# A change to a kernel

A Trainium2 kernel in Tile. Each change is traced through the code before it is run; then its result is given, and at the end why.

## The inputs

From the reference program:

~~~python
D_MODEL = 1024
BATCH = 1
SEQ = 1024
DEPTH = 1
RET_HEADS = 4
RET_QK_DIM = 32
RET_V_DIM = 64
RET_CHUNK = 128
RET_QK_WIDTH = RET_HEADS * RET_QK_DIM
RET_V_WIDTH = RET_HEADS * RET_V_DIM
ROPE_BASE = 10000.0
GMLP_GROUPS = 4
GMLP_GROUP_CH = 64
GMLP_WIDTH = GMLP_GROUPS * GMLP_GROUP_CH
GMLP_CHUNK = 128
CONV_WIDTH = 256
CONV_K = 3
N_BRANCH = 3
BRANCH_WIDTH = 256
GATE_RANK = 128
IN_SPLITS = [RET_QK_WIDTH, RET_QK_WIDTH, RET_V_WIDTH, RET_V_WIDTH,
             GMLP_WIDTH, GMLP_WIDTH,
             CONV_WIDTH, CONV_WIDTH, CONV_WIDTH,
             N_BRANCH * GATE_RANK]
IN_WIDTH = sum(IN_SPLITS)
N_EXPERTS = 32
TOP_K = 4
D_FF = 256
SWIGLU_LIMIT = 7.0
SWIGLU_ALPHA = 1.702
MOE_BLOCK = 512
DEEPNORM_ALPHA = (2.0 * DEPTH) ** 0.25
DEEPNORM_BETA = (8.0 * DEPTH) ** -0.25
LN_EPS = 1e-5
kernel_name = "hybrid_retention_gmlp_shortconv_moe_deepnorm"
_first_inputs = setup_inputs
_narrow_inputs = setup_inputs
~~~

The reference program's inputs, by name, type and shape:

~~~text
x: float32 [1, 1024, 1024]
c: float32 [1, 1024]
positions: int32 [1, 1024]
w_ada: float32 [1, 1024, 6144]
b_ada: float32 [1, 6144]
w_in: float32 [1, 1024, 2432]
gmlp_ln_g: float32 [1, 256]
gmlp_ln_b: float32 [1, 256]
w_spatial: float32 [1, 4, 128, 128]
b_spatial: float32 [1, 4, 128]
conv_w: float32 [1, 3, 256]
w_branch: float32 [1, 3, 256, 1024]
w_gate_up: float32 [1, 3, 128, 1024]
b_gate: float32 [1, 3, 1024]
w_out: float32 [1, 1024, 1024]
ln1_g: float32 [1, 1024]
ln1_b: float32 [1, 1024]
w_router: float32 [1, 1024, 32]
b_router: float32 [1, 32]
w_gu: float32 [1, 32, 1024, 512]
b_gu: float32 [1, 32, 512]
w_down: float32 [1, 32, 256, 1024]
b_down: float32 [1, 32, 1024]
ln2_g: float32 [1, 1024]
ln2_b: float32 [1, 1024]
~~~

## The kernel

This version passes the check below. Parts that the changes do not touch are left out, as marked.

~~~python
import math
from contextlib import ExitStack
import concourse.bass as bass
import concourse.tile as tile
from concourse import mybir
F32 = mybir.dt.float32
F32R = mybir.dt.float32r
I32 = mybir.dt.int32
U32 = mybir.dt.uint32
AF = mybir.ActivationFunctionType
ALU = mybir.AluOpType
AX = mybir.AxisListType
# ... lines 13 to 15 left out
D = 1024
S = 1024
NT = S // P
KC = D // P
E = 32
F = 256
# ... lines 22 to 28 left out
ORDER = [0, 1, 2] + [j for m in range(3, 12) for j in (6 + 2 * m, m, 7 + 2 * m)] + [30, 31]
# ... lines 30 to 79 left out
class Ring:
    def __init__(self, slots, order=None):
        self.slots = slots
        self.order = order or (lambda i: i % len(slots))
        self.loads, self.tiles, self.user = [], [], {}
# ... lines 85 to 90 left out
    def fill(self):
        while self.issued < (len(self.loads) if self.limit is None else min(len(self.loads), self.limit)):
            i = self.order(self.issued)
# ... lines 94 to 116 left out
    def allow(self, n):
        self.limit = n
        self.fill()
def body(ctx, tc, A, out, offs, dbg=None):
    nc = tc.nc
    V, G, SC, PE, SY = nc.vector, nc.gpsimd, nc.scalar, nc.tensor, nc.sync
    dbg = dbg or {}
    keep = ctx.enter_context(tc.tile_pool(name="keep", bufs=1))
    rawp = ctx.enter_context(tc.tile_pool(name="rawp", bufs=1))
    sm = ctx.enter_context(tc.tile_pool(name="sm", bufs=2))
    ps = ctx.enter_context(tc.tile_pool(name="ps", bufs=1, space=PSUM))
    dr = ctx.enter_context(tc.tile_pool(name="dr", bufs=1, space=DRAM))
    bigp = ctx.enter_context(tc.tile_pool(name="bigp", bufs=1))
    ph = ctx.enter_context(tc.tile_pool(name="ph", bufs=1))
    def right_pool(name):
        st = ctx.enter_context(ExitStack())
        return st, st.enter_context(tc.tile_pool(name=name, bufs=1, side="right", reuse_waits="tile"))
# ... lines 134 to 137 left out
    def bank(i=None):
        if i is None:
            i = avail.pop(0)
            avail.append(i)
        return ps.tile([P, 512], F32, tag=f"b{i}", name="bank")
# ... lines 143 to 154 left out
    SLOTS = dict(x=["w5", "w6", "w7"], o=["w8", "w9", "big"], xT=["r0", "r1"],
                 gu=["u6", "u7", "w0", "w1", "w2", "w3", "u14", "u15", "u0", "u1", "u2", "u3", "u4", "u5", "u8", "u9"],
                 aT=["t2"] * 3, bgu=["acc"] * 2, dn=["r2", "r3", "dn0", "dn1"], gt=["gt"], sg=["sg"], up=["up"],
                 tt=["tt"])
    COUNT = dict(t2=3, acc=2, gt=2, sg=2, up=2, tt=9)
    mb = [None]
    turn = {}
    def slot(kind, shape, dt=F32):
# ... lines 163 to 165 left out
        pool = keep if kind == "tt" else bigp if tag == "big" else mb[0] if kind in ("gt", "sg", "up") or tag[:2] == "dn" else ph
# ... lines 167 to 171 left out
    h2_d = dr.tile([S + P, D], F32, name="h2_d")
# ... lines 173 to 176 left out
    def split(src, hi, lo, eng=V):
        SC.copy(hi, src)
        eng.tensor_tensor(lo, src, hi.bitcast(F32), op=ALU.subtract)
    def mm3(o, lh, ll, rh, rl, first, last):
        PE.matmul(o, lh, rh, start=first, stop=False)
# ... lines 182 to 188 left out
    blk = lambda i: slice(i * P, (i + 1) * P)
    cc = keep.tile([P, KC], F32, name="cc")
    SY.dma_start(cc, A["c"].rearrange("o (k p) -> p (o k)", p=P))
    ce = keep.tile([P, A["ce"].shape[1]], F32, name="ce")
# ... lines 193 to 198 left out
    toki = keep.tile([P, NT], I32, name="toki")
    def ada_pair(sl, q):
        def f(t):
            for a in range(2):
                c0 = a * D + sl * 256
                SY.dma_start(
                    t.rearrange("p (k a f) -> p k a f", k=2, a=2)[:, :, a, :],
                    A["w_ada"][q * 256:(q + 1) * 256, c0:c0 + 256].rearrange("(k p) f -> p k f", p=P))
# ... lines 207 to 211 left out
    def x_load(t):
        return lambda r: SY.dma_start(r, A["x"][blk(t), :])
# ... lines 214 to 224 left out
    def add_ada():
        if todo:
            ring.add(ada_load(*todo.pop(0)))
# ... lines 228 to 243 left out
    ring.allow(4)
# ... lines 245 to 257 left out
    ring.allow(None)
    csg = keep.tile([P, KC], F32, name="csg")
    SC.activation(csg, cc, AF.Sigmoid)
    cact = keep.tile([P, KC], F32, name="cact")
    V.tensor_mul(cact, cc, csg)
    ada_acc = {}
    def ada_unit(cg, q, on_pe=None):
# ... lines 265 to 268 left out
        for k in range(2):
            kk = q * 2 + k
            if on_pe is not None and k:
                for j in range(4):
                    PE.matmul(on_pe[:, j:j + 1], w[:, k, blk(j)], cact[:, kk:kk + 1], start=(kk == 1 and j == 0), stop=False)
# ... lines 274 to 278 left out
    adaT = keep.tile([P, 16], F32, name="adaT")
    def ada_cols(sl, pa, first):
        for j in range(4):
            PE.matmul(pa[:, j:j + 1], ada_acc["c", sl][:, blk(j)], ones[:, 0:1], start=first, stop=(first or j == 3))
# ... lines 283 to 287 left out
    def ada_late_cols(cg):
        b = bank()
        for j in range(4):
            PE.matmul(b[:, j:j + 1], ada_acc[cg][:, blk(j)], ones[:, 0:1], start=True, stop=True)
        V.tensor_scalar(adaL[:, 4 * cg - 16:4 * cg - 12], b[:, 0:4], 0.0 if cg in (6, 7) else 1.0, None, op0=ALU.add)
    def ada_late_rows():
# ... lines 294 to 296 left out
        G.dma_start(ada_d.rearrange("(j p) -> j p", p=P), late_r)
    hT = {(k, hf): halves(unit(hf * 8 + k)) for k in range(KC) for hf in range(2)}
    hb = {}
    def h_T(k, hf):
        b = hb[k, hf] = bank()
        for j in range(4):
            PE.transpose(b[:, blk(j)], xt[4 * hf + j][:, blk(k)], ident)
    def h_evac(k, hf, eng):
        b, full = hb.pop((k, hf)), t2("full")
        hi, lo = hT[k, hf]
# ... lines 307 to 310 left out
        SC.copy(hi, full)
        G.tensor_tensor(lo, full, hi.bitcast(F32), op=ALU.subtract)
# ... lines 313 to 324 left out
    def ada_next():
        if len(row_due) > 1:
            ada_late_cols(row_due.pop(0))
            row_due.pop(0)
# ... lines 329 to 336 left out
    def proj_tok(b, g, t, ks, c0, n):
        hf, ts = t // 4, blk(t % 4)
        for k in ks:
            w = wch[g, k]
            mm3(b[:, :n], hT[k, hf][0][:, ts], hT[k, hf][1][:, ts], w[:, 0, c0:c0 + n], w[:, 1, c0:c0 + n],
                k == 0, k == KC - 1)
    def proj_T(b, g, c0, hf, ks):
        for k in ks:
            w = wch[g, k]
            mm3(b, w[:, 0, c0:c0 + P], w[:, 1, c0:c0 + P], hT[k, hf][0], hT[k, hf][1], k == 0, k == KC - 1)
# ... lines 347 to 373 left out
    ret, on = {}, {}
# ... lines 375 to 392 left out
    def ret_O(t):
        r = ret.pop(t)
# ... lines 395 to 397 left out
        for h in range(H):
            PE.matmul(op[:, h * 64:(h + 1) * 64], r["sc"][:, blk(h)], r["v"][:, h * 64:(h + 1) * 64],
# ... lines 400 to 440 left out
    def gate_in(t, b):
        sg = sgs[:, t, :]
        SC.activation(sg, b[:, :256], AF.Sigmoid)
        SC.copy(gu[:, t, :], b[:, 256:512])
        V.tensor_mul(sg, b[:, :256], sg)
# ... lines 446 to 452 left out
        on[t] = o_
    def r_out(t):
        tp = bank()
        for j in range(2):
            PE.transpose(tp[:, blk(j)], on[t][:, blk(j)], ident)
        rT = pr.tile([P, 256], F32, tag="bTs", name="rT", bufs=2)
        SC.copy(rT, tp[:, :256])
        G.dma_start(bT_d[0:2, :, blk(t)].rearrange("b p s -> p b s"), rT.rearrange("p (b s) -> p b s", b=2))
    pa = bank()
    acc = [bank(i) for i in range(5)]
    def first_step(op, a):
# ... lines 464 to 487 left out
        elif op == "W":
            w_unit(0, sl, G)
# ... lines 490 to 502 left out
    for i in range(5, 24):
# ... lines 504 to 519 left out
        if t == 7 and g < 2:
            w_unit(g + 1, 1)
            w_unit(g + 1, 2, G if g else V)
# ... lines 523 to 555 left out
        if i == 18:
            wsT = pr.tile([P, 512], F32, name="wsT")
            tp = bank()
            for q in range(4):
                PE.transpose(tp[:, blk(q)], wsr[:, q, :], ident)
# ... lines 561 to 575 left out
    def gmlp_z():
        for g in range(4):
            zb = bank()
            PE.matmul(zb, wsT[:, blk(g)], gvn[:, :, g * 64:(g + 1) * 64], start=True, stop=True)
# ... lines 580 to 582 left out
    def gmlp_T(ts):
        for t in ts:
            tp = bank()
            for j in range(2):
                PE.transpose(tp[:, blk(j)], gu[:, t, blk(j)], ident)
            sT = pr.tile([P, 256], F32, tag="bTs", name="sT", bufs=2)
            SC.copy(sT, tp[:, :256])
            G.dma_start(bT_d[2:4, :, blk(t)].rearrange("b p s -> p b s"), sT.rearrange("p (b s) -> p b s", b=2))
    def conv(j, ccs, z):
# ... lines 592 to 596 left out
        G.dma_start(bT_d[4 + j], ccs)
# ... lines 598 to 600 left out
    def wb_load(d, i):
        def f(r):
            r3 = r[:, :384].rearrange("p (j f) -> p j f", f=P)
            SY.dma_start(r3[:, 0:2, :], A["w_branch"][i, :, blk(d)].rearrange("(k p) f -> p k f", p=P))
            SY.dma_start(r3[:, 2, :], A["w_gate_up"][i, :, blk(d)])
# ... lines 606 to 630 left out
    for n, (kind, g, c0, j, hf) in enumerate(steps):
# ... lines 632 to 660 left out
        if n == 11:
            w_unit(g + 1, 2, G)
            w_unit(g + 1, 3, G)
# ... lines 664 to 695 left out
    py_stack, py = right_pool("py")
# ... lines 697 to 705 left out
    for d in range(1, KC):
        for i in range(3):
            ring.add(wb_load(d, i))
    for k in range(KC):
        ring.add(lambda r, k=k: SY.dma_start(r, A["w_out"][blk(k), :]))
# ... lines 711 to 714 left out
    def expert_load(s, q):
        def f(r):
            if s not in regs:
                ids = dyn["early"] if s < EARLY else dyn["slot"]
                regs[s] = SY.value_load(ids[0:1, s:s + 1], min_val=0, max_val=E - 1)
            e = bass.ds(regs[s], 1)
            if q < 4:
                SY.dma_start(r.rearrange("p (k f) -> p k f", k=2),
                             A["w_gu"][e, q * 256:(q + 1) * 256, :].rearrange("o (k p) f -> p (o k) f", p=P))
            else:
                SY.dma_start(r, A["w_down"][e, blk(q - 4), :].rearrange("o p f -> p (o f)"))
        return f
    vecs = py.tile([32, P], F32, name="vecs")
    wr = py.tile([P, KC, E], F32, name="wr")
    csv = pg.tile([P, 2, E], F32, name="csv")
    wrg = pg.tile([P, KC, E], F32, name="wrg")
    red = py.tile([P, 2, E], F32, name="red")
    vT = py.tile([P, 32], F32, name="vT")
    def router_weights():
# ... lines 734 to 739 left out
        V.tensor_mul(wrg, wr, vT[:, 0:8, None].to_broadcast([P, KC, E]))
        V.tensor_mul(wr, wr, vT[:, 8:16, None].to_broadcast([P, KC, E]))
# ... lines 742 to 749 left out
    def spare_rows():
# ... lines 751 to 753 left out
        G.memset(zero, 0.0)
        for dst in (h2_d, y_d):
# ... lines 756 to 759 left out
    def wo_fold():
        r = ring.get()
        G.tensor_mul(r, r, G1)
# ... lines 763 to 778 left out
    for d in range(KC):
# ... lines 780 to 783 left out
        for hf in range(2):
            hs = half_of(hf)
            acc = None
            for i in range(3):
# ... lines 788 to 791 left out
                for kk in range(2):
                    j = 2 * i + kk
                    mm3(yb, wb[:, 0, blk(kk)], wb[:, 1, blk(kk)], bT[j, hf][0], bT[j, hf][1], kk == 0, kk == 1)
                sg = t2("sg")
                SC.activation(sg, gb, AF.Sigmoid, bias=bgT[:, i * 8 + d:i * 8 + d + 1])
                if i == 0:
                    acc = py.tile([P, 512], F32, tag="macc", name="macc", bufs=2)
                    V.tensor_mul(acc, yb, sg)
                else:
                    V.tensor_mul(sg, yb, sg)
                    V.tensor_add(acc, acc, sg)
                if d == 0 and hf == 0:
                    bT_unit(i, 1)
                if hf == 1 and d + 1 < KC:
                    wb_unit(d + 1, i, G if d == 4 else V)
                if d == 1 and hf == 0 and i == 0:
                    SY.dma_start(G1, bcast(ada_d, D))
                    for j, src in enumerate((A["ln1_g"], A["ln1_b"], ada_d[2048:3072], ada_d[1024:2048])):
                        SY.dma_start(vecs[8 * j:8 * j + 8], src.rearrange("(j p) -> j p", p=P))
                    SY.dma_start(wr, A["w_router"].rearrange("(k p) e -> p k e", p=P))
                if d == 2 and hf == 0 and i == 0:
                    spare_rows()
                if d == 4 and hf == 0 and i == 0:
                    router_weights()
                if d == 4 and hf == 1 and i == 0:
                    router_rows()
                if d == 7:
                    if hf == 0 or i < 2:
                        wo_fold()
                    if hf == 1 and i > 0:
                        wo_split()
            split(acc, *mg[d, hf])
    py_stack.close()
    pw_stack, pw = right_pool("pw")
    BP = pw.tile([P, D], F32, name="BP")
    r3 = rtile(3)
    GP, g2 = r3[:, :D], [r3[:, D:D + 512], r3[:, D + 512:]]
    AG = pw.tile([P, D], F32, name="AG")
    tg = pw.tile([P, D], F32, tag="h2", name="tg", bufs=2)
    tb = pw.tile([P, D], F32, tag="h2", name="tb", bufs=2)
    bd = [ph.tile([P, 512], F32, tag="acc", name="bdh", bufs=2) for _ in range(2)]
    def w_loads():
        SY.dma_start(GP, bcast(ada_d, D, 2048))
        SY.dma_start(tg, bcast(A["ln1_g"], D))
        SY.dma_start(tb, bcast(A["ln1_b"], D))
        SY.dma_start(BP, bcast(ada_d, D, 1024))
        for hf in range(2):
            for j in range(3):
                SY.dma_start(bd[hf][E * j:E * j + E], A["b_down"][:, half_of(hf)])
            SY.dma_start(g2[hf][:3 * E], bcast(ada_d, 512, 3072 + hf * 512, 3 * E))
        SY.dma_start(toki, A["tok"])
    def w_consts():
        SC.mul(AG, tg, ALPHA)
        for hf in range(2):
            h = half_of(hf)
            tbg = t2("tbg")
            G.tensor_mul(tbg, tb[:, h], GP[:, h])
            G.tensor_add(BP[:, h], BP[:, h], tbg)
        for hf in range(2):
            G.tensor_mul(bd[hf][:3 * E], bd[hf][:3 * E], g2[hf][:3 * E])
        G.tensor_mul(GP, GP, tg)
    def b_sum(hf):
        b_ = bd[hf][:3 * E]
        V.scalar_tensor_tensor(b_, tb[:3 * E, half_of(hf)], ALPHA, b_, op0=ALU.mult, op1=ALU.add)
    def b_split(hf):
        h, b_ = half_of(hf), bd[hf][:3 * E]
        SC.copy(bd3[:3 * E, h], b_)
        V.tensor_sub(bd3[E:2 * E, h], b_[E:2 * E], bd3[E:2 * E, h].bitcast(F32))
    cnts = [keep.tile([P, E], F32, name=f"cnt{t}") for t in range(NT + 1)]
# ... lines 861 to 866 stand in the diff
    def mix_mm(b, t, hf, ks):
        for k in ks:
            m = mg[k, t // 4]
            mm3(b, m[0][:, blk(t % 4)], m[1][:, blk(t % 4)], wo[k][hf][0], wo[k][hf][1], k == 0, k == KC - 1)
    def ln_half(t, hf, b):
        if hf == 0:
            tk[t] = dict(x=ring.get(), st=sm.tile([P, 2, 6], F32, name="stt"), xT=[None, None])
        x, st = tk[t]["x"], tk[t]["st"]
        V.scalar_tensor_tensor(x[:, half_of(hf)], x[:, half_of(hf)], ALPHA, b, op0=ALU.mult, op1=ALU.add)
        V.bn_stats(st[:, hf, :], x[:, half_of(hf)])
    def stats(t):
        mv = sm.tile([P, 2], F32, name="mv")
        V.bn_aggr(mv, tk[t]["st"].rearrange("p a b -> p (a b)"))
        q = sm.tile([P, 3], F32, name="q", bufs=3)
        V.tensor_scalar(q[:, 0:1], mv[:, 1:2], EPS, None, op0=ALU.add)
        SC.activation(q[:, 0:1], q[:, 0:1], AF.Sqrt)
        V.tensor_scalar(q[:, 1:2], mv[:, 0:1], -1.0, None, op0=ALU.mult)
        V.reciprocal(q[:, 0:1], q[:, 0:1])
        V.tensor_mul(q[:, 2:3], q[:, 0:1], q[:, 1:2])
        tk[t]["q"] = q
    def x_raw_T(t, hf):
        b = bank()
        for j in range(4):
            PE.transpose(b[:, blk(j)], tk[t]["x"][:, blk(hf * 4 + j)], ident)
        xt = t2("xt")
        SC.copy(xt, b)
        tk[t]["xT"][hf] = xt
    def norm(t):
        x, q = tk[t]["x"], tk[t]["q"]
        SC.activation(x, x, AF.Identity, bias=q[:, 2:3], scale=q[:, 0:1])
    def h2_mul(t):
        h2 = pw.tile([P, D], F32, tag="h2", name="h2", bufs=2)
        (G if t in (1, 2) else V).tensor_mul(h2, tk[t]["x"], GP)
        tk[t]["h2"] = h2
    def h2_out(t):
        h2 = tk[t]["h2"]
        G.tensor_add(h2, h2, BP)
        SY.dma_start(h2_d[blk(t + 1), :], h2)
    def y_scale(t):
        G.tensor_mul(tk[t]["x"], tk[t]["x"], AG)
    def logits(t, ks):
        if 0 in ks:
            tk[t]["lb"] = bank()
        lb = tk[t]["lb"]
        for k in ks:
            PE.matmul(lb[:, :E], tk[t]["xT"][k // 4][:, blk(k % 4)], wrg[:, k, :], start=(k == 0), stop=(k == KC - 1))
    def route(t):
        lb, q = tk[t].pop("lb"), tk[t]["q"]
        lgt = sm.tile([P, E], F32, name="lgt")
        V.scalar_tensor_tensor(lgt, csv[:, 0, :], q[:, 1:2], lb[:, :E], op0=ALU.mult, op1=ALU.add)
        V.scalar_tensor_tensor(lgt, lgt, q[:, 0:1], csv[:, 1, :], op0=ALU.mult, op1=ALU.add)
        m8 = sm.tile([P, 8], F32, name="m8")
        V.max(m8, lgt)
        i8 = sm.tile([P, 8], U32, name="i8")
        V.max_index(i8, m8, lgt)
        ef = sm.tile([P, 4], F32, name="ef")
        V.tensor_copy(ef, i8[:, :4])
        nm = sm.tile([P, 1], F32, name="nm")
        V.tensor_scalar(nm, m8[:, 0:1], -1.0, None, op0=ALU.mult)
        oh = pw.tile([P, TOPK, E], F32, name="oh", bufs=2)
        V.tensor_tensor(oh, cst("iota_e")[:, None, :].to_broadcast([P, TOPK, E]),
                        ef[:, :, None].to_broadcast([P, TOPK, E]), op=ALU.is_equal)
        M = sm.tile([P, E], F32, name="M")
# ... lines 930 to 945 left out
            route_pair(t)
        oh, wk = tk[t]["oh"], tk[t]["pair"].bitcast(F32)[:, :, 1]
        wd = pw.tile([P, TOPK, E], F32, name="wd", bufs=2)
        V.tensor_mul(wd, oh, wk[:, :, None].to_broadcast([P, TOPK, E]))
        W = sm.tile([P, E], F32, name="W")
        V.tensor_reduce(W, wd.rearrange("p k e -> p e k"), axis=AX.X, op=ALU.add)
        W3 = pw.tile([P, 3 * E], F32R, name="W3", bufs=3)
        V.tensor_copy(W3[:, 0:2 * E].rearrange("p (a e) -> p a e", a=2), W[:, None, :].to_broadcast([P, 2, E]))
        V.tensor_sub(W3[:, 2 * E:], W, W3[:, 0:E].bitcast(F32))
        tk[t]["W3"] = W3
    def places_mm(t):
        pb = bank()
        PE.matmul(pb[:, 0:E], cst("before"), tk[t]["M"], start=True, stop=True)
        PE.matmul(pb[:, E:2 * E], ones, tk[t]["M"], start=True, stop=True)
        tk[t]["pb"] = pb
    def places(t):
        d_ = tk[t]
        pb = d_.pop("pb")
        pos = sm.tile([P, E], F32, name="pos")
        V.tensor_add(pos, pb[:, 0:E], cnts[t])
        V.tensor_add(cnts[t + 1], cnts[t], pb[:, E:2 * E])
        if t == CLOSE - 1:
            V.tensor_tensor(cnts[CLOSE], cnts[CLOSE], dyn["pad"], op=ALU.max)
        d_["pos"] = pos
    def choose():
        key = sm.tile([P, E], F32, name="ckey")
        V.scalar_tensor_tensor(key, cnts[EARLY], 32.0, cst("iota_e"), op0=ALU.mult, op1=ALU.subtract)
        m8 = sm.tile([P, 8], F32, name="m8")
        V.max(m8, key)
        i8 = sm.tile([P, 8], U32, name="i8")
        V.max_index(i8, m8, key)
        early = keep.tile([P, 2 * EARLY], I32, name="early")
        V.tensor_copy(early[:, :EARLY], i8[:, :EARLY])
        ef = sm.tile([P, 4], F32, name="ef")
        V.tensor_copy(ef[:, :EARLY], i8[:, :EARLY])
        V.tensor_scalar(early[:, EARLY:], ef[:, :EARLY], 8.0, None, op0=ALU.mult)
        dyn["early"] = early
        sel = sm.tile([P, EARLY, E], F32, name="sel")
        V.tensor_tensor(sel, key[:, None, :].to_broadcast([P, EARLY, E]),
                        m8[:, :EARLY, None].to_broadcast([P, EARLY, E]), op=ALU.is_equal)
        R2e = keep.tile([2 * E, EARLY], F32R, name="R2e")
        V.tensor_scalar(R2e, ef[:2 * E, :EARLY], cst("expert")[:2 * E], None, op0=ALU.is_equal)
        pad = keep.tile([P, E], F32, name="pad")
        V.tensor_scalar(pad, sel[:, 0, :], 256.0, None, op0=ALU.mult)
        V.scalar_tensor_tensor(pad, sel[:, 1, :], 128.0, pad, op0=ALU.mult, op1=ALU.add)
        bonus = keep.tile([P, E], F32, name="bonus")
        V.scalar_tensor_tensor(bonus, sel[:, 2, :], 64.0, pad, op0=ALU.mult, op1=ALU.add)
        dyn.update(pad=pad, bonus=bonus, R2e=R2e)
    def row_of(t):
        d_ = tk[t]
        oh = pw.tile([P, TOPK, E], F32, tag="wd", name="at", bufs=2)
        V.tensor_mul(oh, d_["oh"], d_["pos"][:, None, :].to_broadcast([P, TOPK, E]))
        pk = sm.tile([P, TOPK], I32, name="pk")
        with nc.allow_low_precision(reason="whole numbers"):
            V.tensor_reduce(pk, oh, axis=AX.X, op=ALU.add)
        pb2 = sm.tile([P, TOPK], I32, name="pb2")
        V.tensor_scalar(pb2, pk, 7, None, op0=ALU.logical_shift_right)
        V.tensor_scalar(pk, pk, 127, None, op0=ALU.bitwise_and)
        pf = sm.tile([P, TOPK], F32, name="pf")
        V.scalar_tensor_tensor(pf, pk, 256.0, pb2, op0=ALU.mult, op1=ALU.add)
        idx = sm.tile([P, TOPK], I32, name="idx")
        V.scalar_tensor_tensor(idx, d_["ef"], 8.0, pf, op0=ALU.mult, op1=ALU.add)
# ... lines 1008 to 1014 stand in the diff
                tc.declare_no_dep(s_.ins, o_.ins, reason="other rows of the table")
            scat.append(s_)
    def W_T(t):
        WT = bank()
        PE.transpose(WT[:3 * E, :P], tk[t]["W3"].bitcast(F32), ident)
        W3T = sm.tile([3 * E, P], F32R, name="W3T", bufs=3)
        SC.copy(W3T, WT[:3 * E, :P])
        tk[t]["W3T"] = W3T
    def y_mm(t):
        tk[t]["yb"] = []
        for hf in range(2):
            b = bank()
            PE.matmul(b, tk[t]["W3T"], bd3[:3 * E, half_of(hf)], start=True, stop=True)
            tk[t]["yb"].append(b)
    def y_add(t):
        x = tk[t]["x"]
        for hf in range(2):
            V.tensor_add(x[:, half_of(hf)], x[:, half_of(hf)], tk[t]["yb"][hf])
    def y_store(t):
        SY.dma_start(y_d[blk(t + 1), :], tk.pop(t)["x"])
    bb = [bank() for _ in range(4)]
    for k in range(KC):
        if k >= 2:
            wo_split()
        if 2 <= k < 5:
            wo_fold()
        if k == 4:
            w_loads()
        for j in range(4):
            mix_mm(bb[j], j // 2, j % 2, [k])
    w_consts()
    bd3 = big("bd3", F32R)
    def ln_first(t):
        for hf in range(2):
            ln_half(t, hf, bb[2 * t + hf])
        stats(t)
    ln_first(0)
    NS = len(PLAN)
    nblk = PLAN
    order = ORDER
    ew = {s: dict(gu=[None] * 8, dn=[None] * 2) for s in range(NS)}
    segs, xg, xTs = {}, {}, {}
    turns = [0, 0, 0, 1, 2, 0, 7, 8, 6, 1, 3, 2] + [0, 7, 8, 6, 1, 3, 2, 4, 5] * NS
    mring = Ring([(ph, "w4")] + [x_slot(t) for t in range(3, NT)] + [(ph, f"u{j}") for j in (10, 11, 12)],
                 lambda i: turns[i])
    mring.limit = 0
    def expert_loads(s):
        for q in range(6):
            mring.add(expert_load(s, q), (s, q))
    def expert_split(s, q):
        r = mring.take((s, q))
        hi_, lo_ = slot("gu", [P, D], F32R), slot("gu", [P, D], F32R)
        for k in range(2):
            ew[s]["gu"][2 * q + k] = (hi_[:, half_of(k)], lo_[:, half_of(k)])
        def hi():
            SC.copy(hi_, r)
        def lo(eng=V):
            eng.tensor_tensor(lo_, r, hi_.bitcast(F32), op=ALU.subtract)
            mring.give((s, q))
        return hi, lo
    def expert_units(s, engs=(V, V, V, V, G, G)):
        def gu_unit(q):
            def f():
                hi, lo = expert_split(s, q)
                hi()
                lo(engs[q])
            return f
        def dn_unit(k):
            def f():
                r = mring.take((s, 4 + k))
                w = slot("dn", [P, 2, D], F32R)
                split(r, w[:, 0, :], w[:, 1, :], engs[4 + k])
                mring.give((s, 4 + k))
                ew[s]["dn"][k] = w
            return f
        return [gu_unit(q) for q in range(4)] + [dn_unit(k) for k in range(2)]
    e0, e1, e2, e3 = order[:4]
    for s in (e0, e1, e2, e3):
        expert_loads(s)
    units = [expert_units(e0, (V, V, V, G, V, V)), expert_units(e1, (V, V, G, G, G, G))]
# ... lines 1095 to 1098 left out
    def table_load(s, first=0, n=None):
        n = n or nblk[s]
        ids, j = (dyn["early"], EARLY + s) if s < EARLY else (dyn["slot"], E + s)
        if s not in bases:
            bases[s] = SY.value_load(ids[0:1, j:j + 1], min_val=0, max_val=8 * E - 8)
        tt = slot("tt", [P, 4, 2], I32)
        SY.dma_start(tt[:, 0:n, :], tabv[:, first:, :][:, bass.ds(bases[s], n), :])
        for i in range(n):
            segs[s, first + i] = tt[:, i, :]
    bases = {}
    def gather(b):
        if b:
            x = slot("x", [P, D])
        else:
            x = pw.tile([P, D], F32, name="x0")
        src = h2_d[0:(CLOSE + 1) * P, :] if b < 3 else h2_d
        G.indirect_dma_start(out=x, out_offset=None, in_=src,
                             in_offset=bass.IndirectOffsetOnAxis(ap=segs[blocks[b]][:, 0:1], axis=0))
        xg[b] = x
    blocks = [(0, 0), (0, 1), (1, 0), (0, 2), (0, 3), (1, 1)] + [(s, i) for s in order[2:] for i in range(nblk[s])]
    NB = len(blocks)
    for i in range(2, NT):
        u = max(i - 1, 2) if i > 2 else 0
        b = bank()
        mix_mm(b, i, 0, range(KC))
# ... lines 1124 to 1128 left out
        if i == 3:
            h2_mul(1)
            h2_out(1)
            y_scale(1)
            route_w(1)
            places_mm(1)
        for v in due:
            W_T(v)
# ... lines 1137 to 1144 left out
        if i == 4:
            mring.allow(3)
            SY.dma_start(bgf[0:E], A["b_gu"])
            SY.dma_start(bgf[E:], A["b_gu"])
        if i == NT - 1:
            gather(0)
        h2_mul(u)
        h2_out(u)
        y_scale(u)
        logits(u, range(KC))
        mix_mm(b, i, 1, range(2, 6))
        if i > 4:
            units[0][i - 5]()
        if i == NT - 1:
            SC.copy(bgu, bgf)
            V.tensor_sub(bgu[E:], bgf[E:], bgu[E:].bitcast(F32))
        route(u)
        if 3 < i < NT - 1:
            for v in due:
                y_mm(v)
        elif i == NT - 1:
            x_raw_T(i, 0)
        if i == 2:
            x_raw_T(1, 0)
            x_raw_T(1, 1)
            b_sum(0)
            b_sum(1)
            b_split(0)
        places_mm(u)
        places(u)
        if i == NT - 1:
            for v in due:
                y_mm(v)
            route_w(u)
            mix_mm(b, i, 1, range(6, KC))
            mring.allow(6)
            break
        if i == 3:
            b_split(1)
        mix_mm(b, i, 1, range(6, KC))
        if i == 3:
            y_mm(0)
        route_w(u)
        if i == 2:
            norm(1)
            logits(1, range(KC))
            route(1)
        for v in (1, u) if i == 3 else (u,):
            row_of(v)
            to_table(tk[v]["idx"], tk[v]["pair"])
        ln_half(i, 1, b)
        stats(i)
        if i == EARLY:
            choose()
        for v in due:
            y_add(v)
            y_store(v)
            ring.free()
        if i == NT - 2:
            table_load(0, 0, 2)
            table_load(1, 0, 1)
        if i > 4:
            mring.allow(i - 1)
        due = [0] if i == 2 else [1, 2] if i == 3 else [u]
    def x_T(b):
        x = xg.pop(b)
        xT = slot("xT", [P, 2, D], F32R)
        for hf in range(2):
            p_ = bank()
            for j in range(4):
# ... lines 1215 to 1221 stand in the diff
        else:
            gt_, sg, up = (slot(n, [P, F]) for n in ("gt", "sg", "up"))
# ... lines 1224 to 1232 stand in the diff
        for _ in range(n):
            if pend:
                pend.pop(0)()
    def gu_mm(b, ks=range(KC)):
        s, i = blocks[b]
        xT = xTs[b]
        if 0 in ks:
            col = dyn["R2e"][:, s:s + 1] if s < EARLY else dyn["R2"][:, s:s + 1]
            gbs[b] = bank()
            PE.matmul(gbs[b], col.to_broadcast([2 * E, P]), bgu, start=True, stop=False)
        g = gbs[b]
        for k in ks:
            hi, lo = ew[s]["gu"][k]
            mm3(g, xT[:, 0, blk(k)], xT[:, 1, blk(k)], hi, lo, False, k == KC - 1)
        return g
    def act_T(b, up):
        p_ = bank()
        for j in range(2):
            PE.transpose(p_[:, blk(j)], up[:, blk(j)], ident)
        aT = slot("aT", [P, 2, F], F32R)
        split(p_[:, :F], aT[:, 0, :], aT[:, 1, :])
        acts[b] = aT
    outs = {}
    def down(b):
        s, i = blocks[b]
        aT = acts.pop(b)
        o = slot("o", [P, D])
        for hf in range(2):
            p_ = bank()
            for k in range(2):
                w = ew[s]["dn"][k]
                mm3(p_, aT[:, 0, blk(k)], aT[:, 1, blk(k)], w[:, 0, half_of(hf)], w[:, 1, half_of(hf)], k == 0, k == 1)
            V.scalar_tensor_tensor(o[:, half_of(hf)], p_, segs[s, i].bitcast(F32)[:, 1:2], G2[:, half_of(hf)],
                                   op0=ALU.mult, op1=ALU.mult)
        outs[b] = o
    def scatter(b):
        G.indirect_dma_start(out=y_d, out_offset=bass.IndirectOffsetOnAxis(ap=segs[blocks[b]][:, 0:1], axis=0), in_=outs.pop(b),
                             in_offset=None, compute_op=ALU.add, bounds_check=S + P - 1, oob_is_err=True)
    def order_experts():
        cnt = cnts[NT]
        dg = keep.tile([E, 2, E], F32, name="dg")
        col = keep.tile([E, 2], F32, name="col")
        key = keep.tile([E, E], F32, name="key")
        V.scalar_tensor_tensor(key, dyn["bonus"][:E], 32.0, cnt[:E], op0=ALU.mult, op1=ALU.add)
        V.scalar_tensor_tensor(key, key, 32.0, cst("iota_e")[:E], op0=ALU.mult, op1=ALU.subtract)
        V.tensor_mul(dg[:, 0, :], key, ident[:E, :E])
        V.tensor_mul(dg[:, 1, :], cnt[:E], ident[:E, :E])
        V.tensor_reduce(col, dg, axis=AX.X, op=ALU.add)
        gt = keep.tile([E, E], F32, name="gt")
        rank = keep.tile([E, 1], F32, name="rank")
        V.tensor_scalar(gt, key, col[:, 0:1], None, op0=ALU.is_gt)
        V.tensor_reduce(rank, gt, axis=AX.X, op=ALU.add)
        R = keep.tile([E, E], F32, name="R")
        V.tensor_scalar(R, cst("iota_e")[:E], rank, None, op0=ALU.is_equal)
        tb0 = keep.tile([E, 1], F32, name="tb0")
        V.tensor_scalar(tb0, cst("col")[:E], 8.0, None, op0=ALU.mult)
        remc = col[:, 1:2]
        rep = keep.tile([E, 2 * E], F32, name="rep")
        V.tensor_copy(rep[:, :E], ident[:E, :E])
        V.tensor_copy(rep[:, E:], ident[:E, :E])
        return R, remc, tb0, rep
    def expert_slots(R, remc, tb0, rep):
        op = bank()
# ... lines 1296 to 1298 left out
        slot = keep.tile([1, 2 * E], I32, name="slot")
        V.tensor_copy(slot, op[0:1, 0:2 * E])
        R2 = keep.tile([2 * E, E], F32R, name="R2")
        V.tensor_copy(R2, op[:2 * E, 2 * E:3 * E])
        dyn.update(slot=slot, R2=R2)
    def leftover_blocks(R, remc, tb0, rep):
        pl = keep.tile([E, 1], F32, name="pl")
        Rp = keep.tile([E, E], F32, name="Rp")
        V.tensor_mul(Rp, R, cst("plan")[:E])
        V.tensor_reduce(pl, Rp, axis=AX.X, op=ALU.add)
        lo_ = keep.tile([E, 1], F32, name="lo_")
        V.scalar_tensor_tensor(lo_, pl, -float(P), remc, op0=ALU.mult, op1=ALU.add)
        nb = keep.tile([E, 1], I32, name="nb")
        V.tensor_scalar(nb, lo_, 0.0, 127.0, op0=ALU.max, op1=ALU.add)
        V.tensor_scalar(nb, nb, 7, None, op0=ALU.logical_shift_right)
        nbf = keep.tile([E, 1], F32, name="nbf")
        V.tensor_copy(nbf, nb)
        yield
        op = bank()
        PE.matmul(op[:E, 0:1], cst("before")[:E, :E], nbf, start=True, stop=True)
        PE.matmul(op[0:1, 1:2], nbf, ones[:E, 0:1], start=True, stop=True)
        cum = keep.tile([E, 1], F32, name="cum")
        V.tensor_copy(cum, op[:E, 0:1])
        ovl = keep.tile([1, 1 + 2 * 64], I32, name="ovl")
        V.tensor_copy(ovl[:, 0:1], op[0:1, 1:2])
        cumi = keep.tile([E, 1], F32, name="cumi")
        V.tensor_add(cumi, cum, nbf)
        o1 = keep.tile([E, 64], F32, name="o1")
        V.tensor_scalar(o1, cst("iota64")[:E], cumi, None, op0=ALU.is_lt)
        o2 = keep.tile([E, 64], F32, name="o2")
        V.scalar_tensor_tensor(o2, cst("iota64")[:E], cum, o1, op0=ALU.is_ge, op1=ALU.mult)
        tbo = keep.tile([E, 1], F32, name="tbo")
        V.tensor_add(tbo, tb0, pl)
        V.tensor_sub(tbo, tbo, cum)
        yield
        op = bank()
        PE.matmul(op[0:1, 0:64], cst("col")[:E], o2, start=True, stop=True)
        PE.matmul(op[0:1, 64:128], tbo, o2, start=True, stop=True)
        V.tensor_copy(ovl[:, 1:65], op[0:1, 0:64])
        V.tensor_add(ovl[:, 65:129], op[0:1, 64:128], cst("iota64")[0:1])
        yield ovl
    t, w = NT - 1, NT - 2
    SC.activation(spacer, eps[0:1], AF.Sqrt)
    mring.allow(9)
    G2 = unit(13, F32)
    SY.dma_start(G2, bcast(ada_d, D, 3072))
    ln_half(t, 1, b)
    x_T(0)
    x_raw_T(t, 1)
    W_T(w)
    stats(t)
    for v in due:
        y_add(v)
        y_store(v)
    row_of(w)
    gather(1)
    units[0][3]()
    mring.allow(10)
    gu_mm(0, range(0, 2))
    logits(t, range(KC))
    norm(t)
    route(t)
    x = tk[t]["x"]
# ... lines 1362 to 1410 stand in the diff
                ovl = next(ovl_steps)
            if b == 5 or b > 5 and i == 0:
                at = 1 if b == 5 else order.index(s)
                for f in pend:
                    f()
                pend = []
                if at > 1 and at + 3 < NS:
                    table_load(order[at + 3])
                    expert_loads(order[at + 3])
# ... lines 1420 to 1447 stand in the diff
            for src in ("ln2_g", "ln2_b"):
                pool, tag = free.pop()
# ... lines 1450 to 1458 stand in the diff
    n_over = nc.values_load(ovl[0:1, 0:1], min_val=0, max_val=64)
    with tc.For_i(0, n_over) as i:
        ev = SY.value_load(ovl[0:1, bass.ds(i + 1, 1)], min_val=0, max_val=E - 1)
        tv = SY.value_load(ovl[0:1, bass.ds(i + 65, 1)], min_val=0, max_val=8 * E - 1)
        tt = slot("tt", [P, 4, 2], I32)
        SY.dma_start(tt[:, 0:1, :], tabv[:, bass.ds(tv, 1), :])
        bg = slot("o", [P, D])[0:1, :512]
        SY.dma_start(bg, A["b_gu"][bass.ds(ev, 1), :])
        x = slot("x", [P, D])
        G.indirect_dma_start(out=x, out_offset=None, in_=h2_d,
                             in_offset=bass.IndirectOffsetOnAxis(ap=tt[:, 0, 0:1], axis=0))
        xT = slot("xT", [P, 2 * D])[:, :D]
        for half in range(2):
            b = bank()
            for j in range(4):
                k = half * 4 + j
                PE.transpose(b[:, j * P:(j + 1) * P], x[:, k * P:(k + 1) * P], ident)
            SC.copy(xT[:, half * 512:(half + 1) * 512], b)
        g = bank()
        PE.matmul(g, ones[0:1, :], bg, start=True, stop=False)
        for q in range(4):
            r = slot("x", [P, D]).rearrange("p (k f) -> p k f", k=2)
            SY.dma_start(r, A["w_gu"][bass.ds(ev, 1), q * 256:(q + 1) * 256, :].rearrange(
                "o (k p) f -> p (o k) f", p=P))
            for k in range(2):
                kk = q * 2 + k
                PE.matmul(g, xT[:, kk * P:(kk + 1) * P], r[:, k, :], start=False, stop=kk == KC - 1)
        up = swiglu(g)
        b = bank()
        for j in range(2):
            PE.transpose(b[:, j * P:(j + 1) * P], up[:, j * P:(j + 1) * P], ident)
        aT = slot("aT", [P, 2 * F])[:, :F]
        SC.copy(aT, b[:, :F])
        rd = []
        for k in range(2):
            r = slot("o", [P, D])
            SY.dma_start(r, A["w_down"][bass.ds(ev, 1), k * P:(k + 1) * P, :].rearrange("o p f -> p (o f)"))
            V.tensor_mul(r, r, G2)
            rd.append(r)
        o = slot("gu", [P, D])
        for half in range(2):
            hs = slice(half * 512, half * 512 + 512)
            b = bank()
            for k in range(2):
                PE.matmul(b, aT[:, k * P:(k + 1) * P], rd[k][:, hs], start=(k == 0), stop=(k == 1))
            SC.mul(o[:, hs], b, tt.bitcast(F32)[:, 0, 1:2])
        G.indirect_dma_start(out=y_d, out_offset=bass.IndirectOffsetOnAxis(ap=tt[:, 0, 0:1], axis=0), in_=o,
                             in_offset=None, compute_op=ALU.add, bounds_check=S + P - 1, oob_is_err=True)
    ys = []
    for t in range(NT):
        yt = l2_pool[t][0].tile([P, D], F32, tag=l2_pool[t][1], name="yt") if t < len(l2_pool) else slot("gu", [P, D])
        SY.dma_start(yt, y_d[blk(t + 1), :])
        ys.append(yt)
    rs = [sm.tile([P, 4], F32, tag="rsf", name="rsf", bufs=NT) for t in range(NT)]
    def last_step(what, t):
        y, r = ys[t], rs[t]
        if what == "s":
            stt = sm.tile([P, 2, 6], F32, name="stt")
            for hf in range(2):
                V.bn_stats(stt[:, hf, :], y[:, half_of(hf)])
            V.bn_aggr(r[:, 0:2], stt.rearrange("p a b -> p (a b)"))
        elif what == "q" and t in DVE_STATS:
            SC.activation(r[:, 2:3], r[:, 1:2], AF.Sqrt, bias=eps)
        elif what == "q":
# ... lines 1523 to 1525 left out
            SC.activation(r[:, 2:3], r[:, 1:2], AF.Sqrt, bias=eps, scale=1.0 / D)
# ... lines 1527 to 1534 left out
        elif what == "o":
            G.tensor_add(y, y, l2[1])
        elif what == "p":
            V.scalar_tensor_tensor(y, y, r[:, 2:3], l2[1], op0=ALU.mult, op1=ALU.add)
        else:
            SY.dma_start(out[blk(t), :], y)
# ... lines 1541 to 1566 left out
~~~

## The check

Each version is built for the chip and then run in the instruction-level simulator with its race detector on. The run must end, and the outputs must be finite and agree with the reference within bounds. A version can fail by a data race, a semaphore race, a deadlock, NaN or inf, wrong values, a read of memory that it has not written, or a refusal by the build. The simulator fills memory that was never written with NaN and refuses most reads of bytes that still belong to an earlier tile. Tile gives a tile its slot at its first write; tiles of one tag take their slots in the order in which the code first writes them, while other ready work may be reordered; a deadlock over slots is found when the kernel is built.

## Change 1, to the kernel above

~~~diff
--- before.py
+++ after.py
@@ -861,6 +861,7 @@
     G.memset(cnts[0], 0.0)
     scat = []
     spacer = keep.tile([1, 1], F32, name="spacer")
+    gap = keep.tile([1, 1], F32, name="gap")
     eps = keep.tile([P, 1], F32, name="eps")
     G.memset(eps, EPS)
     tk = {}
@@ -1008,7 +1009,7 @@
         d_["idx"] = idx
     def to_table(idx, pair):
         for k in range(TOPK):
-            G.memset(spacer, 0.0)
+            G.memset(gap, 0.0)
             s_ = G.indirect_dma_start(out=tab_d, out_offset=bass.IndirectOffsetOnAxis(ap=idx[:, k:k + 1], axis=0),
                                       in_=pair[:, k, :], in_offset=None)
             for o_ in scat:
@@ -1215,7 +1216,7 @@
                 PE.transpose(p_[:, blk(j)], x[:, blk(hf * 4 + j)], ident)
             split(p_, xT[:, 0, half_of(hf)], xT[:, 1, half_of(hf)])
         xTs[b] = xT
-    def swiglu(g, first=False):
+    def swiglu_in(g, first=False):
         if first:
             gs, up = t2("gs"), t2("up0", F)
             gt_, sg = gs[:, :F], gs[:, F:]
@@ -1224,9 +1225,13 @@
         V.tensor_scalar(gt_, g[:, :F], 7.0, None, op0=ALU.min)
         SC.activation(sg, gt_, AF.Sigmoid, scale=1.702)
         V.tensor_scalar(up, g[:, F:], 7.0, -7.0, op0=ALU.min, op1=ALU.max)
+        return gt_, sg, up
+    def swiglu_out(gt_, sg, up):
         V.scalar_tensor_tensor(up, up, 1.0, gt_, op0=ALU.add, op1=ALU.mult)
         V.tensor_mul(up, up, sg)
         return up
+    def swiglu(g, first=False):
+        return swiglu_out(*swiglu_in(g, first))
     pend = []
     acts, gbs = {}, {}
     def pump(n):
@@ -1362,49 +1367,64 @@
     h2 = pw.tile([P, D], F32, tag="h2", name="h2", bufs=2)
     V.tensor_mul(h2, x, GP)
     gu_mm(0, range(2, 5))
-    y_mm(w)
     gather(2)
     to_table(tk[w]["idx"], tk[w]["pair"])
     gu_mm(0, range(5, 6))
+    SC.activation(spacer, eps[0:1], AF.Sigmoid)
+    hi, lo = expert_split(e1, 0)
+    hi()
     places_mm(t)
     places(t)
     gu_mm(0, range(6, KC))
     row_of(t)
     route_pair(t)
+    gsu = swiglu_in(gbs[0], True)
     x_T(1)
+    up = swiglu_out(*gsu)
     for f in units[0][4:]:
         f()
+    lo()
     mring.allow(12)
-    SC.activation(spacer, eps[0:1], AF.Sigmoid)
     to_table(tk[t]["idx"], tk[t]["pair"])
-    up = swiglu(gbs[0], True)
+    G.tensor_add(h2, h2, BP)
+    SY.dma_start(h2_d[blk(t + 1), :], h2)
     route_w(t)
-    G.tensor_add(h2, h2, BP)
+    gu_mm(1)
+    act_T(0, up)
+    table_load(0, 2, 2)
+    table_load(1, 1, 1)
+    up = swiglu(gbs[1], True)
+    x_T(2)
+    for f in units[1][1:4]:
+        f()
+    down(0)
+    W_T(t)
+    act_T(1, up)
+    gather(3)
+    y_scale(t)
+    gu_mm(2, range(0, 4))
+    for v in (w, t):
+        y_mm(v)
     y_add(w)
     y_store(w)
-    SY.dma_start(h2_d[blk(t + 1), :], h2)
-    gu_mm(1, range(0, KC))
-    W_T(t)
-    y_scale(t)
-    for f in units[1][:4]:
-        f()
-    table_load(0, 2, 2)
-    table_load(1, 1, 1)
     parts = order_experts()
-    y_mm(t)
+    gu_mm(2, range(4, KC))
     expert_slots(*parts)
+    mring.allow(18)
     y_add(t)
     y_store(t)
-    mring.allow(18)
-    table_load(order[2])
-    table_load(order[3])
+    for e in order[2:5]:
+        table_load(e)
     ovl_steps = leftover_blocks(*parts)
     pw_stack.close()
     pg_stack.close()
     mb[0] = ctx.enter_context(tc.tile_pool(name="mb", bufs=1, side="right", reuse_waits="tile"))
+    expert_loads(order[4])
+    mring.allow(None)
+    gather(4)
     for f in units[1][4:]:
         f()
-    for b in range(NB + 1):
+    for b in range(2, NB + 1):
         if b < NB:
             s, i = blocks[b]
             if b in (2, 3, 4):
@@ -1420,28 +1440,17 @@
                 if at + 1 < NS:
                     pend = expert_units(order[at + 1])
             per = 6 if b == 5 else -(-6 // nblk[s])
-            if b:
-                if b > 1:
-                    gu_mm(b)
-                pump(min(per, 4))
-                if b == 1:
-                    act_T(0, up)
-                up = swiglu(gbs.pop(b))
-                xTs.pop(b)
-                if b == 1:
-                    gather(3)
-                    mring.allow(None)
-                    table_load(order[4])
-                if b + 1 < NB:
-                    x_T(b + 1)
-        if b:
-            down(b - 1)
+            if b > 2:
+                gu_mm(b)
+            pump(min(per, 4))
+            up = swiglu(gbs.pop(b))
+            xTs.pop(b)
+            if b + 1 < NB:
+                x_T(b + 1)
+        down(b - 1)
         if b < NB:
-            if b:
-                act_T(b, up)
+            act_T(b, up)
             pump(per - 4)
-        if b == 1:
-            expert_loads(order[4])
         if b == NB - 1:
             free = [pool_tag for n, pool_tag in enumerate(mring.slots) if mring.user[n] in mring.done]
             l2 = []
@@ -1450,9 +1459,8 @@
                 l2.append(pool.tile([P, D], F32, tag=tag, name="l2"))
                 SY.dma_start(l2[-1], bcast(A[src], D))
             l2_pool = free
-        if b >= 2:
-            scatter(b - 2)
-        if 0 < b < NB - 3:
+        scatter(b - 2)
+        if b < NB - 3:
             gather(b + 3)
     scatter(NB - 1)
     SC.activation(spacer, eps[0:1], AF.Sqrt)
~~~

### Trace

1. Hunks in order.
   - `gap`: a new [1, 1] F32 tile in `keep`.
   - `to_table`: the GpSimd memset goes to `gap`, not `spacer`.
   - `swiglu` is cut into `swiglu_in` and `swiglu_out`; tags `t2`, or `gt`/`sg`/`up`.
   - Tail: `y_mm(w)`, the h2 store, `gu_mm(1)`, `act_T(0)`, the second `swiglu`, `x_T(2)`, `down(0)`, `act_T(1)`, `gather(3)`, `gu_mm(2)`, the table loads and the `mring.allow` calls move; banks, `t2`, `w5..w9`, `r0/r1`, `gu` tags and mring slots are touched.
   - Loop: starts at b = 2, with the b = 0 and b = 1 work removed.
   - `scatter` and `gather` lose their low-b guards.

2. `gap`. Written by `G.memset(gap, 0.0)` and read by no printed line, so nothing can see an unwritten value. `spacer` is still written by `SC.activation(spacer, eps[0:1], ...)`; `eps` is memset beforehand. Does dropping the ScalarE/GpSimd tie remove a needed wait? Scatter data order comes from `idx`, `pair` and `tab_d`, and the memset touched none of them. The growth is one padded tile; the total cannot be formed from what is printed.

3. `swiglu_in` returns `gt_, sg, up`; `swiglu_out(*gsu)` takes the same three. The For_i body's `swiglu(g)` composes both with first=False. All ops keep their engines and operands. In the tail, `x_T(1)` sits between the halves; it takes two banks and an xT slot, no `t2`.

4. `t2` has three buffers (`COUNT = dict(t2=3, ...)`). First writes in code order: gs0, up0, aT0, gs1, up1, aT1. Could gs1 wait on something later? gs0's last read is `swiglu_out(*gsu)`, before `act_T(0, up)`. up0's last read is the transpose in `act_T(0, up)`, before the second `swiglu`. aT1 needs a third slot: gs1 is dead once the second swiglu has run, and aT0 is dead after `down(0)`; both precede `act_T(1, up)`. The earlier `xt` pair ends with `logits(t, range(KC))`. No cycle.

5. PSUM banks rotate through `avail.pop(0)`, whose length is left out. Number the mix bank of i = 7 as 0. The printed loop lines then take W_T 1, logits 2, x_raw_T 3, places 4, y_mm(5) 5 and 6, and, if the left-out lines take no other mix bank, bank 0 is read afterwards by `ln_half(t, 1, b)`. The passing code would then need at least seven banks; with eight, the tail runs:
   - x_T(0) 7, 8; x_raw_T 9; W_T(w) 10; gbs[0] 11; logits(t) 12; places 13; x_T(1) 14, 15.
   - gbs[1] 16; act_T(0) 17; x_T(2) 18, 19; down(0) 20, 21; W_T(t) 22; act_T(1) 23.
   - gbs[2] 24; y_mm(w) 25, 26; y_mm(t) 27, 28; expert_slots 29.

   Number 19 reuses 11, which `swiglu_in(gbs[0], True)` finished before 14. Number 21 reuses 13, finished by `places(t)`. Number 24 reuses 16, finished by the second swiglu. gbs[2] stays open through 29, a span of six, and is read at b = 2 before `x_T(3)` takes banks. Seven banks suffice too. Its split accumulation keeps its own bank: the bias matmul has start=True, later ones continue it, and no other group uses that bank, so the zero-region clearing described in the Trainium skill's PSUM page cannot hit it.

6. mring. `turns` sends loads 0..5 (expert e0) to slots 0,0,0,1,2,0, loads 6..11 (e1) to 7,8,6,1,3,2, and loads 12..17 to 0,7,8,6,1,3.
   - `expert_split(e1, 0)` takes load 6, admitted by `mring.allow(9)`.
   - `units[1][1:4]` take loads 7, 8, 9, admitted by allow(9) and allow(10); slot 1 was given back by `units[0][3]()`.
   - `allow(12)` adds load 10 in slot 3, which is x_slot(5), and load 11 in slot 2. Tile 5 is `due`, stored by the first `y_store(v)`; slot 2 is given back by `units[0][4:]`. `lo()` gives load 6 before this call.

   `allow(18)` now precedes `y_store(t)`. Does load 12..17 need x_slot(7)? Those slots are 0,7,8,6,1,3; x_slot(7) is slot 5, load 20. Slot 3's load 10 is given back by `units[1][4]`, so load 17 follows that. Loads 19 and 20 use slots 4 and 5 (tiles 6 and 7) and come only after `allow(None)`, behind both stores. The body of `fill` is partly left out.

7. Expert weights. `gu_mm(1)` is block (0, 1), expert 0, complete since `units[0][3]()`. `gu_mm(2, range(0, 4))` is (1, 0): quarter 0 comes from `hi()`/`lo()`, quarters 1..3 from `units[1][1:4]`, all earlier. No quarter is split twice. `down(0)` uses `ew[0]["dn"]` from `units[0][4:]` and `G2`. Expert 1's down tiles are dn0/dn1 in `mb[0]`; `units[1][4:]` still follows the opening of `mb`.

8. `o` slots are `["w8", "w9", "big"]`. Could `down` overwrite `bd3`, presumably held in `big`, before the delayed `y_mm`? `down(0)` takes w8, `down(1)` w9 at b = 2, and `down(2)` big at b = 3, after both `y_mm` calls. That suspicion closes.

9. Gathers. `gather(3)` is (0, 2); `table_load(0, 2, 2)` sets segs (0, 2) and (0, 3) after both `to_table` calls. It reads all of `h2_d`, whose last rows are now stored before `gu_mm(1)`. The x slots run w5, w6, w7, then w5 again for `gather(4)`, after `x_T(1)`. xT goes r0, r1, r0: `x_T(2)` follows all of `gu_mm(0)`. In the loop b = 2 issues `gather(5)`, so no block is missed or doubled. The last trip, b = NB, runs `down(NB - 1)` and `scatter(NB - 2)`, then `scatter(NB - 1)`.

10. y path. W_T(w) and W_T(t) hold two W3T tiles of three buffers. `y_scale(t)` writes x after `norm`, and after the h2 product has read x. `y_add(w)` and `y_add(t)` follow their matmuls. `scatter(0)` at b = 2 follows both `y_store` calls, so the accumulate lands on stored rows; the read-modify-write warning of the Trainium skill's DMA page is met by the tracked dependence on `y_d`.

11. Indices. `table_load` of order[3] and order[4], and loads from 18 on, use `dyn["slot"]`, written by `expert_slots` beforehand. Block 2 uses `dyn["R2e"]`. Loop b = 2 does not repeat `gu_mm(2)`, by `if b > 2`. `pend` is empty there, so `pump` does nothing. Each `act_T` and `down` runs once per block: 0 and `act_T(1)` in the tail, `down(1)` at b = 2.

12. Pools. Every `pw` and `pg` tile (x0, h2, BP, AG, W3, wrg among them) has its last access before `pw_stack.close()`. After the close only `ph`, `keep`, `sm`, `bigp` and `mb` tiles are used.

13. Weighing. No fault was found. The riskiest new access is `down(0)` with `gu_mm(2)` ahead of the late `y_mm` calls; it closes because `SLOTS["o"]` starts with w8 and w9. What remains open is the unseen `fill` and the space for `gap`. The forecast is a pass.

Verdict before the run: it passes the check (chance of passing: 85 in 100).

### Result

The version passed the check.

## Why change 1 passed

A near version deadlocked:

~~~text
DeadlockException: Deadlock detected!
Tile bank_5160 (needed by I-5161, InstMatmult from kernel.py::1216) is waiting for a slot of tag 'b1' of pool 'ps' (bufs=1); all of that tag's slots are held by bank_4993.
If the tiles on a line above must be live at the same time, raise bufs= for their tag or give some of them another tag.
  line 1571, in kernel: with tile.TileContext(nc) as tc, ExitStack() as ctx, tc.manual_schedule():
~~~

From that version to this one:

~~~diff
--- before.py
+++ after.py
@@ -1368,5 +1368,4 @@
     V.tensor_mul(h2, x, GP)
     gu_mm(0, range(2, 5))
-    y_mm(w)
     gather(2)
     to_table(tk[w]["idx"], tk[w]["pair"])
@@ -1405,5 +1404,6 @@
     y_scale(t)
     gu_mm(2, range(0, 4))
-    y_mm(t)
+    for v in (w, t):
+        y_mm(v)
     y_add(w)
     y_store(w)
~~~

The weak place is how long `y_mm(w)` holds its two PSUM banks, since only `y_add(w)` frees them. The changed tail puts `gu_mm(1)`, `act_T(0, up)`, `x_T(2)` and `down(0)` ahead of `y_add(w)`. In the near version `y_mm(w)` still stood after `gu_mm(0, range(2, 5))`. Calling its banks n and n+1, `places_mm(t)` takes n+2, `x_T(1)` n+3 and n+4, `gbs[1]` n+5, `act_T(0)` n+6, and `x_T(2)` n+7 and n+8. A rotation of seven or eight banks comes back to n there.

The message agrees: the waiting InstMatmult, I-5161, is at the transpose in `x_T`, and tag 'b1' is held by bank_4993, likely a `y_mm(w)` bank. `y_add(w)` is written behind Vector work that needs `x_T(2)`. The build runs under `tc.manual_schedule()`, whose working is not printed; if it keeps the Vector engine to the written order, neither can advance.

In the passing version `for v in (w, t):` takes four banks just before `y_add(w)`, and only `expert_slots` takes one more before `y_add(t)`. The kernel before the change kept the early `y_mm(w)`, but its `y_add(w)` stood before `gu_mm(1, range(0, KC))`, only three banks on. The deciding rule, a bufs=1 tag held by a live tile, comes from the message.

On a chip. No chip run of this version is shown, and a pass in the simulator leaves that open.

The trace in hindsight. Step 5 decided it: it numbers the rotation, puts `y_mm` at 25 to 28 and `expert_slots` at 29, and finds no early reuse. It never names the late `y_mm(w)` as the protection; step 13 ranks the `o` slots first instead. Step 12's list of the pools used after the close is too short, since the banks of `ps`, the DRAM tiles of `dr` and the tiles of `rawp` in `mring` are used there too; this does not touch its conclusion. Step 5's "at least seven banks" rests on left-out lines: `logits(u)` reads `tk[u]["xT"]`, so `x_raw_T` for tile 6 runs in unprinted lines and its banks were not counted. The order from `x_T(0)` on stands recounted. Step 6 rests on the unseen `fill`, step 8 on the unseen `big`. The pass settles the space for `gap`, and those doubts for the simulator only.

To carry over. When new bank-taking work is moved between a matmul and the read that frees its PSUM tile, count the rotating banks taken in between; if the rotation comes back first, bring the producer and its read closer together, as the passing version does.
